# A change to a kernel

A Trainium2 kernel in Tile for eight cores. Each change is traced through the code before it is run; then its result is given, and at the end why.

## The inputs

From the reference program:

~~~python
D_MODEL = 1024
BATCH = 1
SEQ = 1024
DEPTH = 1
MEM_LEN = 256
SB_HEADS = 8
SB_HEAD_DIM = D_MODEL // 16
SB_WIDTH = SB_HEADS * SB_HEAD_DIM
SB_BLOCK = 128
RET_HEADS = 4
RET_QK_DIM = D_MODEL // 8
RET_V_DIM = 2 * RET_QK_DIM
RET_QK_WIDTH = RET_HEADS * RET_QK_DIM
RET_V_WIDTH = RET_HEADS * RET_V_DIM
RET_CHUNK = 128
ROPE_BASE = 10000.0
N_BRANCHES = 2
OFF_SB_Q = 0
OFF_SB_K = OFF_SB_Q + SB_WIDTH
OFF_SB_V = OFF_SB_K + SB_WIDTH
OFF_RET_Q = OFF_SB_V + SB_WIDTH
OFF_RET_K = OFF_RET_Q + RET_QK_WIDTH
OFF_RET_V = OFF_RET_K + RET_QK_WIDTH
OFF_RET_G = OFF_RET_V + RET_V_WIDTH
OFF_GATE = OFF_RET_G + RET_V_WIDTH
IN_WIDTH = OFF_GATE + N_BRANCHES * D_MODEL
MEM_HEADS = 4
MEM_HEAD_DIM = D_MODEL // MEM_HEADS
FFN_HIDDEN = -(-8 * D_MODEL // (3 * 256)) * 256
DN_ALPHA = (2.0 * DEPTH) ** 0.25
DN_BETA = (8.0 * DEPTH) ** -0.25
LN_EPS = 1e-5
kernel_name = "hybrid_stickbreak_retention_deepnorm"
_drawn_inputs = setup_float32
def setup_float32(seed: int = 0) -> dict:
    key = jax.random.key(0)
    ks = jax.random.split(key, 24)
    nrm = lambda k, shape: jax.random.normal(k, shape, jnp.float32)
    def dense(k, fan_in, fan_out, scale=1.0):
        return nrm(k, (DEPTH, fan_in, fan_out)) * (fan_in ** -0.5) * scale
    gain = lambda k: 1.0 + 0.02 * nrm(k, (DEPTH, D_MODEL))
    bias = lambda k, n: 0.02 * nrm(k, (DEPTH, n))
    col_scale = jnp.concatenate([
        jnp.ones((OFF_SB_V,), jnp.float32),
        jnp.full((SB_WIDTH,), DN_BETA, jnp.float32),
        jnp.ones((2 * RET_QK_WIDTH,), jnp.float32),
        jnp.full((RET_V_WIDTH,), DN_BETA, jnp.float32),
        jnp.ones((RET_V_WIDTH + N_BRANCHES * D_MODEL,), jnp.float32)])
    mem_kv_scale = jnp.concatenate([jnp.ones((D_MODEL,), jnp.float32),
                                    jnp.full((D_MODEL,), DN_BETA, jnp.float32)])
    return {
        "x": nrm(ks[0], (BATCH, SEQ, D_MODEL)),
        "mem": nrm(ks[1], (BATCH, MEM_LEN, D_MODEL)),
        "w_in": dense(ks[2], D_MODEL, IN_WIDTH) * col_scale,
        "b_gate": bias(ks[3], N_BRANCHES * D_MODEL),
        "w_sb_o": dense(ks[4], SB_WIDTH, D_MODEL),
        "w_ret_o": dense(ks[5], RET_V_WIDTH, D_MODEL),
        "w_mix_o": dense(ks[6], D_MODEL, D_MODEL, DN_BETA),
        "ln1_g": gain(ks[7]),
        "ln1_b": bias(ks[8], D_MODEL),
        "w_mem_q": dense(ks[9], D_MODEL, D_MODEL),
        "w_mem_kv": dense(ks[10], D_MODEL, 2 * D_MODEL) * mem_kv_scale,
        "w_mem_o": dense(ks[11], D_MODEL, D_MODEL, DN_BETA),
        "ln2_g": gain(ks[12]),
        "ln2_b": bias(ks[13], D_MODEL),
        "w_ffn_in": dense(ks[14], D_MODEL, 2 * FFN_HIDDEN, DN_BETA),
        "w_ffn_out": dense(ks[15], FFN_HIDDEN, D_MODEL, DN_BETA),
        "ln3_g": gain(ks[16]),
        "ln3_b": bias(ks[17], D_MODEL),
    }
def setup_float32(seed=0):
    import zlib
    import numpy as np
    out = dict(_drawn_inputs(seed))
    spreads = {}
    factors = {'b_gate': 38.346,
     'ln1_g': 7.769,
     'ln1_b': 8.092,
     'ln2_g': 7.929,
     'ln2_b': 7.542,
     'ln3_g': 8.162,
     'ln3_b': 8.212}
    for name, (base, spread) in spreads.items():
        noise = np.random.default_rng([zlib.crc32(name.encode()), seed]).standard_normal(out[name].shape)
        drawn = base * np.exp(spread * noise) if base else spread * noise
        out[name] = __import__('jax').numpy.asarray(drawn.astype(out[name].dtype))
    for name, factor in factors.items():
        out[name] = (out[name] * factor).astype(out[name].dtype)
    return out
def setup_inputs():
    return {k: jnp.asarray(v).astype(jnp.bfloat16) for k, v in setup_float32(0).items()}
~~~

## The kernel

This version passes the check below. Parts that the changes do not touch are left out, as marked.

~~~python
import math
import ml_dtypes
import numpy as np
import concourse.bass as bass
from concourse import mybir
from concourse.libnrt import PhysicalAddress, get_dma_mask_from_physical, logical_to_physical_core_id
BF = mybir.dt.bfloat16
F32 = mybir.dt.float32
ACT = mybir.ActivationFunctionType
ALU = mybir.AluOpType
AX = mybir.AxisListType
ALPHA = 2.0 ** 0.25
EPS = 1e-5
GROUPS = [list(range(8))]
def input_shard_spec():
    return {}
def _chip(arm):
    base = arm.logical - arm.logical % 8
    return arm.logical % 8, [logical_to_physical_core_id(base + r, arm.node_id_4, trn_type="TRN2") for r in range(8)]
def _engines(src, dsts, per):
    free, got = 0xFFFF, {}
    for d in sorted(dsts, key=lambda d: bin(get_dma_mask_from_physical(src, d)).count("1")):
        ok = [e for e in range(16) if (free & get_dma_mask_from_physical(src, d)) >> e & 1][:per]
        assert len(ok) == per
        got[d] = sum(1 << e for e in ok)
        free &= ~got[d]
    return got
def _send_all(tc, cc, sem, pieces_of):
    for arm in tc.SwitchCoreId([mybir.EngineType.Pool]):
        rank, phys = _chip(arm)
        masks = _engines(phys[rank], phys, 2)
        transfers = []
        for r in range(8):
            pa = PhysicalAddress.from_phys(phys[r])
            transfers.append(bass.RemoteDMATransfer(
                dma_engine_mask=masks[phys[r]],
                pieces=[([a], [bass.Dst(b, rid=pa.rid, pnc=pa.pnc, write_sem=sem.sem)]) for a, b in pieces_of(rank, r)],
            ))
        cc.remote_dma_fused(transfers)
def _send_pair(tc, cc, sem, pieces):
    for arm in tc.SwitchCoreId([mybir.EngineType.Pool]):
        rank, phys = _chip(arm)
        peer = phys[rank ^ 1]
        pa = PhysicalAddress.from_phys(peer)
        cc.remote_dma_fused([bass.RemoteDMATransfer(
            dma_engine_mask=_engines(phys[rank], [peer], 8)[peer],
            pieces=[([a], [bass.Dst(b, rid=pa.rid, pnc=pa.pnc, write_sem=sem.sem)]) for a, b in pieces])])
    cc.wait_inc(sem, 8, acquire=[b for _, b in pieces])
def _consts():
    bf = ml_dtypes.bfloat16
    i = np.arange(128)
    ident = np.eye(128, dtype=np.float32)
    maskneg = np.where(i[None, :] >= i[:, None], -1e30, 0.0)
    mask01 = (i[None, :] >= i[:, None]).astype(np.float32)
    ones = np.ones((128, 128), np.float32)
    hi = np.float32(bf(ALPHA))
    lo = np.float32(bf(ALPHA - float(hi)))
    misc = np.concatenate([ident, maskneg, ones / 1024, ones / 256, ident * hi, ident * lo], 1).astype(bf)
    half = 64
    inv = (1.0 / (np.float32(10000.0) ** (np.arange(half, dtype=np.float32) / np.float32(half)))).astype(np.float32)
    ang = (np.arange(1024, dtype=np.float32)[:, None] * inv[None, :]).astype(np.float32)
    cos = np.cos(ang).T
    sin = np.sin(ang).T
    rope = np.concatenate([np.concatenate([cos, cos], 0), np.concatenate([sin, -sin], 0)], 1).astype(bf)
    lg = np.log1p(-np.exp2(-5.0 - np.arange(4, dtype=np.float64)))
    pos = np.arange(1024, dtype=np.float64)
    ksc = np.exp(lg[:, None] * (512.0 - pos)[None, :]) * (128.0 ** -0.5)
    ksc = ksc.reshape(4, 8, 128).transpose(0, 2, 1).astype(np.float32)
    isc = np.exp(lg[:, None] * (pos - 512.0)[None, :]).astype(bf)
    dec = np.where(mask01 > 0, np.exp(lg[:, None, None] * (i[None, None, :] - i[None, :, None])), 0.0) * (128.0 ** -0.5)
    return misc, rope, ksc, isc, dec.astype(np.float32)
def kernel(tc, ins, outs):
# ... lines 73 to 80 left out
    PE, AC = mybir.EngineType.PE, mybir.EngineType.Activation
# ... lines 82 to 85 left out
    w_in_k = kt(w_in)
    pid = nc.sync.partition_id()
    head2 = pid // 2
    half = pid % 2
    tl = tc.sbuf_pool(name="tl", bufs=1)
    ra = tc.sbuf_pool(name="ringA", bufs=10)
    pp = tc.psum_pool(name="ps", bufs=1)
    with tl as tl, ra as ringA, pp as psp, tc.manual_schedule(engines={PE, AC}):
        def ps(shape, dt=F32, tag="g", bufs=4):
            return psp.tile(shape, dt, name="ps", tag=tag, bufs=bufs)
        def slot(ring):
            return ring.tile([128, 8, 512], BF, name="wr", tag="wr")
        def load_cols(ring, w_k, c0, n=512):
            t = slot(ring)
            nc.sync.dma_start(out=t[:, :, 0:n], in_=w_k[:, :, c0:c0 + n])
            return t
        def load_after(ins_, load):
            tc.add_manual_dep(load.ins, ins_.ins.name, mybir.DependencyInfo(mybir.DependencyClass.Sync, mybir.DependencyReason.DATA), reason="an exchange first")
        def copy(e, out, in_):
            return nc.scalar.copy(out, in_) if e == "A" else nc.vector.tensor_copy(out, in_)
        def transpose_rows(dst, src, e):
            p = ps([128, 8, 128], BF, "t", 2)
            for k in range(8):
                nc.tensor.transpose(p[:, k, :], src[:, k * 128:(k + 1) * 128], ident)
            return copy(e, dst, p[:])
        def lin1(w, src, mn=4):
            p = ps([128, 4, 128])
            for m in range(mn):
                for k in range(8):
                    nc.tensor.matmul(p[:, m, :], w[:, k, m * 128:(m + 1) * 128], src[:, k, :], start=k == 0, stop=k == 7)
            return p
        def linT(dst_fn, wch, src, kn=8):
            for hf in range(len(wch)):
                p = ps([128, 4, 128])
                for m in range(4):
                    for k in range(kn):
                        nc.tensor.matmul(p[:, m, :], wch[hf][:, k, m * 128:(m + 1) * 128], src[:, k, :], start=k == 0, stop=k == kn - 1)
                dst_fn(hf, p)
        nc.scalar.preload_act_table_set("sigmoid_and_others")
        sbT = tl.tile([128, 4, 128], BF, name="sbT")
        rtT = tl.tile([128, 8, 128], BF, name="rtT")
        kv = tl.tile([128, 8, 512], BF, name="kv")
        gate = tl.tile([128, 16, 128], BF, name="gate")
        sg = tl.tile([128, 8, 128], BF, name="sg")
        xoT = tl.tile([128, 8, 128], BF, name="xoT")
        vT = tl.tile([128, 48], F32, name="vT")
        nbg = tl.tile([128, 16], F32, name="nbg")
        epsc = tl.tile([128, 1], F32, name="epsc")
        nc.gpsimd.memset(epsc[:], EPS)
        ln3 = tl.tile([128, 2, 1024], BF, name="ln3")
        misc = tl.tile([128, 6, 128], BF, name="misc")
        ident, maskneg, mean1024, mean256, aI, aIlo = (misc[:, i, :] for i in range(6))
        with tc.sbuf_pool(name="p1", bufs=1) as p1:
            nc.sync.dma_start(out=misc[:], in_=misc_d[:, :].rearrange("p (a b) -> p a b", b=128))
            send_sb = p1.tile([64, 8, 128], BF, name="send_sb")
            send_rt = p1.tile([128, 8, 128], BF, name="send_rt")
            send_kv = p1.tile([128, 512], BF, name="send_kv")
            xT = p1.tile([128, 8, 1024], BF, name="xT")
            wsbqk = p1.tile([128, 8, 2, 64], BF, name="wsbqk")
            wvv = p1.tile([128, 8, 192], BF, name="wvv")
            wrqk = p1.tile([128, 8, 2, 128], BF, name="wrqk")
            xr = []
            for r in range(8):
                t = p1.tile([128, 1024], BF, name="xr", bufs=4)
                nc.sync.dma_start(out=t[:], in_=x[r * 128:(r + 1) * 128, :])
                xr.append(t)
                transpose_rows(xT[:, :, r * 128:(r + 1) * 128], t, "AV"[r % 2]) if r < 4 else None
                if r == 3:
                    for t in range(2):
                        nc.sync.dma_start(out=wsbqk[:, :, t, :], in_=w_in_k[:, :, bass.ds(pid * 64 + t * 512, 64)])
                    nc.sync.dma_start(out=wvv[:, :, 0:64], in_=w_in_k[:, :, bass.ds(pid * 64 + 1024, 64)])
                    nc.sync.dma_start(out=wvv[:, :, 64:192], in_=w_in_k[:, :, bass.ds(pid * 128 + 2560, 128)])
            for t in range(2):
                nc.sync.dma_start(out=wrqk[:, :, t, :], in_=w_in_k[:, :, bass.ds(head2 * 128 + 1536 + t * 512, 128)])
            rope = p1.tile([128, 2, 1024], BF, name="rope")
            nc.sync.dma_start(out=rope[:], in_=rope_d[:, :].rearrange("p (a b) -> p a b", a=2))
            ksc = p1.tile([128, 8], F32, name="ksc")
            nc.sync.dma_start(out=ksc[:], in_=ksc_d[bass.ds(head2, 1), :, :].rearrange("o p c -> (o p) c"))
            isc = p1.tile([128, 1024], BF, name="isc")
            nc.sync.dma_start(out=isc[:], in_=isc_d[bass.ds(head2, 1), :].broadcast_to([128, 1024]))
            dec = p1.tile([128, 128], F32, name="dec")
            nc.sync.dma_start(out=dec[:], in_=dec_d[bass.ds(head2, 1), :, :].rearrange("o p c -> (o p) c"))
            vecs = tl.tile([48, 128], BF, name="vecs")
# ... lines 169 to 171 left out
            for r in range(2):
                mr = p1.tile([128, 1024], BF, name="xr", bufs=4)
# ... lines 174 to 179 left out
            for t in range(2):
                nc.sync.dma_start(out=wmkv[:, :, t, :], in_=w_mkv_k[:, :, bass.ds(pid * 128 + t * 1024, 128)])
            xo = p1.tile([128, 1024], BF, name="xr", bufs=4)
            nc.sync.dma_start(out=xo[:], in_=x[bass.ds(pid * 128, 128), :])
            wg = [load_cols(ringA, w_in_k, 3584 + i * 512) for i in range(2)]
            wgates = [load_cols(ringA, w_in_k, 4608 + i * 512) for i in range(4)]
            qT = p1.tile([128, 1024], BF, name="qT")
            kT = p1.tile([128, 1024], BF, name="kT")
            nc.gpsimd.memset(qT[64:128, :], 0.0)
            nc.gpsimd.memset(kT[64:128, :], 0.0)
            vsb = p1.tile([128, 8, 64], BF, name="vsb")
            vrt = p1.tile([128, 8, 128], BF, name="vrt")
            def XT(r):
                transpose_rows(xT[:, :, r * 128:(r + 1) * 128], xr[r], "AV"[r % 2])
            def QK(c):
                p = ps([128, 512])
                for k in range(8):
                    nc.tensor.matmul(p[:], wsbqk[:, k, :, :], xT[:, k, c * 512:(c + 1) * 512], start=k == 0, stop=k == 7)
                nc.vector.tensor_scalar(qT[0:64, c * 512:(c + 1) * 512], p[0:64, :], 0.125, None, ALU.mult)
                nc.scalar.copy(kT[0:64, c * 512:(c + 1) * 512], p[64:128, :])
            def VV(r):
                p = ps([128, 2, 256])
                for j in range(2):
                    for k in range(8):
                        nc.tensor.matmul(p[:, j, 0:192], xT[:, k, (r + j) * 128:(r + j + 1) * 128], wvv[:, k, :], start=k == 0, stop=k == 7)
                nc.vector.tensor_copy(vsb[:, r:r + 2, :], p[:, :, 0:64])
                nc.scalar.copy(vrt[:, r:r + 2, :], p[:, :, 64:192])
            W, WT = {}, {}
            def Z(i):
                K = (i + 1) * 128
                beta = p1.tile([128, 1024], BF, name="beta", bufs=3)
                rem = p1.tile([128, 1024], F32, name="rem", bufs=3)
                for c in range(0, K, 512):
                    n = min(512, K - c)
                    last = c + n == K
                    p = ps([128, 512], F32, "z", 2)
                    nc.tensor.matmul(p[:, 0:n], qT[:, i * 128:(i + 1) * 128], kT[:, c:c + n], start=True, stop=not last)
                    if last:
                        nc.tensor.matmul(p[:, n - 128:n], ident, maskneg, start=False, stop=True)
                    nc.scalar.activation(rem[:, c:c + n], p[:, 0:n], ACT.Sigmoid, scale=-1.0)
                    nc.scalar.activation(beta[:, c:c + n], p[:, 0:n], ACT.Sigmoid)
                R = p1.tile([128, 1024], BF, name="R", bufs=3)
                nc.gpsimd.memset(R[:, K - 1:K], 1.0)
                nc.vector.tensor_tensor_scan(R[:, K - 2::-1], rem[:, K - 1:0:-1], rem[:, K - 1:0:-1], 1.0, ALU.mult, ALU.min)
                if i < 4 or i > 5:
                    nc.gpsimd.tensor_tensor(beta[:, 0:K], beta[:, 0:K], R[:, 0:K], ALU.mult)
                else:
                    nc.vector.tensor_tensor(beta[:, 0:K], beta[:, 0:K], R[:, 0:K], ALU.mult)
                W[i] = beta
            def T(i, e):
                p = ps([128, 8, 128], BF, "t", 2)
                for j in range(i + 1):
                    nc.tensor.transpose(p[:, j, :], W[i][:, j * 128:(j + 1) * 128], ident)
                wT = p1.tile([128, 8, 128], BF, name="wT", bufs=2)
                WT[i] = wT
                return copy(e, wT[:, 0:i + 1, :], p[:, 0:i + 1, :])
            def PV(i):
                po = ps([64, 128])
                for j in range(i + 1):
                    nc.tensor.matmul(po[:], vsb[:, j, :], WT[i][:, j, :], start=j == 0, stop=j == i)
                nc.vector.tensor_copy(send_sb[:, i, :], po[:])
            rq = p1.tile([128, 1024], BF, name="rq")
            rk = p1.tile([128, 1024], BF, name="rk")
            rqs = p1.tile([128, 1024], BF, name="rqs")
            def RP(t, c):
                dst = (rq, rk)[t]
                sl = slice(c * 512, (c + 1) * 512)
                p = ps([128, 512])
                for k in range(8):
                    nc.tensor.matmul(p[:], wrqk[:, k, t, :], xT[:, k, sl], start=k == 0, stop=k == 7)
                raw = p1.tile([128, 512], BF, name="rraw", bufs=2)
                nc.scalar.copy(raw[:], p[:])
                ta = p1.tile([128, 512], BF, name="ra", bufs=2)
                tb = p1.tile([128, 512], BF, name="rb", bufs=2)
                nc.vector.tensor_tensor(tb[0:64, :], raw[64:128, :], rope[64:128, 1, sl], ALU.mult)
                nc.vector.tensor_tensor(tb[64:128, :], raw[0:64, :], rope[0:64, 1, sl], ALU.mult)
                nc.gpsimd.tensor_tensor(ta[:], raw[:], rope[:, 0, sl], ALU.mult)
                nc.vector.tensor_tensor(dst[:, sl], ta[:], tb[:], ALU.add)
                if t == 0:
                    nc.gpsimd.tensor_tensor(rqs[:, sl], rq[:, sl], isc[:, sl], ALU.mult)
            krow = p1.tile([128, 8, 128], BF, name="krow")
            st = p1.tile([128, 8, 128], BF, name="st")
            state = p1.tile([128, 7, 128], BF, name="state")
            def KR():
                p = ps([128, 8, 128], BF, "t", 2)
                for j in range(7):
                    nc.tensor.transpose(p[:, j, :], rk[:, j * 128:(j + 1) * 128], ident)
                nc.vector.tensor_tensor(krow[:, 0:7, :], p[:, 0:7, :], ksc[:, 0:7].unsqueeze(2).broadcast_to([128, 7, 128]), ALU.mult)
            def SD(h):
                p = ps([128, 4, 128])
                for a in range(4):
                    n = h * 4 + a
                    nc.tensor.matmul(p[:, a, :], rk[:, n * 128:(n + 1) * 128], rq[:, n * 128:(n + 1) * 128], start=True, stop=True)
                nc.vector.tensor_tensor(st[:, h * 4:h * 4 + 4, :], p[:], dec[:].unsqueeze(1).broadcast_to([128, 4, 128]), ALU.mult)
            def SN():
                for h in range(2):
                    ns = range(4) if h == 0 else range(4, 7)
                    p = ps([128, 4, 128])
                    for n in ns:
                        for j in range(n + 1):
                            nc.tensor.matmul(p[:, n % 4, :], krow[:, j, :], vrt[:, j, :], start=j == 0, stop=j == n)
                    nc.scalar.copy(state[:, ns[0]:ns[-1] + 1, :], p[:, 0:len(ns), :])
            def RO(h):
                p = ps([128, 4, 128])
                for a in range(4):
                    n = h * 4 + a
                    nc.tensor.matmul(p[:, a, :], vrt[:, n, :], st[:, n, :], start=True, stop=n == 0)
                    if n:
                        nc.tensor.matmul(p[:, a, :], state[:, n - 1, :], rqs[:, n * 128:(n + 1) * 128], start=False, stop=True)
                copy("AV"[h], send_rt[:, h * 4:h * 4 + 4, :], p[:])
            def MT():
                return [transpose_rows(memT[:, :, r * 128:(r + 1) * 128], memr[r], "AV"[r]) for r in range(2)][1]
            def MK():
                p = ps([128, 512])
                for k in range(8):
                    nc.tensor.matmul(p[:, 0:256], wmkv[:, k, 0, :], memT[:, k, :], start=k == 0, stop=k == 7)
                for m in range(2):
                    for k in range(8):
                        nc.tensor.matmul(p[:, 256 + m * 128:384 + m * 128], memT[:, k, m * 128:(m + 1) * 128], wmkv[:, k, 1, :], start=k == 0, stop=k == 7)
                nc.vector.tensor_copy(send_kv[:], p[:])
            def xo_vecs():
                transpose_rows(xoT[:], xo, "A")
                pv = ps([128, 64], BF, "t", 2)
                nc.tensor.transpose(pv[:, 0:48], vecs[:], ident[0:48, 0:48])
                nc.vector.tensor_copy(vT[:], pv[:, 0:48])
                nc.vector.tensor_scalar(nbg[:], pv[:, 0:16], -1.0, None, ALU.mult)
            def G(hf, by_exp=False):
                p = lin1(wgates[hf], xoT)
                gs = gate[:, hf * 4:hf * 4 + 4, :]
                if not by_exp:
                    for m in range(4):
                        last = nc.scalar.activation(gate[:, hf * 4 + m, :], p[:, m, :], ACT.Sigmoid, bias=vT[:, hf * 4 + m:hf * 4 + m + 1])
                    return last
                e = tl.tile([128, 4, 128], F32, name="sgt")
                for m in range(4):
                    nc.scalar.activation(e[:, m, :], p[:, m, :], ACT.Exp, bias=nbg[:, hf * 4 + m:hf * 4 + m + 1], scale=-1.0)
                nc.scalar.activation(e[:], e[:], ACT.Ln, bias=1.0)
                nc.scalar.activation(gs, e[:], ACT.Exp, scale=-1.0)
            def SG(hf):
                p = lin1(wg[hf], xoT)
                t = tl.tile([128, 4, 128], F32, name="sgt")
                nc.scalar.activation(t[:], p[:], ACT.Sigmoid)
                nc.vector.tensor_tensor(sg[:, hf * 4:(hf + 1) * 4, :], p[:], t[:], ALU.mult)
            QK(0); VV(0); XT(4); Z(0); VV(2); XT(5); Z(1); XT(6); Z(2); XT(7); Z(3); T(0, "V"); QK(1); T(1, "A"); PV(0); VV(4); VV(6)
            Z(7); T(2, "V"); PV(1); RP(1, 0); T(3, "A"); PV(2); Z(6); PV(3); RP(1, 1); Z(5); MT(); T(7, "A"); RP(0, 0); PV(7); Z(4); MK()
            ca = tc.collective(replica_groups=GROUPS, shared_outs=[kv[:], sbT[:], rtT[:]], sems=2)
            cc = ca.__enter__()
            _send_all(tc, cc, cc.sems[0], lambda rank, r: [(send_kv[:], kv[:, rank, :])])
            cc.wait_inc(cc.sems[0], 16, acquire=[kv[:]])
            xo_vecs(); after_kv = T(6, "A"); RP(0, 1); PV(6); SG(0); KR(); T(5, "A"); SN(); SD(0); PV(5); SD(1); SG(1); T(4, "A"); RO(0); PV(4); RO(1)
            after_send = G(0)
            G(1)
            nc.scalar.preload_act_table_set("natural_log_exp_and_others")
            _send_all(tc, cc, cc.sems[1], lambda rank, r: [
                (send_rt[:, r, :], rtT[:, rank, :]),
                (send_sb[:, r, :], sbT[(rank % 2) * 64:(rank % 2) * 64 + 64, rank // 2, :])])
            cc.wait_inc(cc.sems[1], 16, acquire=[sbT[:], rtT[:]])
            ca.__exit__(None, None, None)
        with tc.sbuf_pool(name="tl2", bufs=1, reuse_waits="tile") as tl2, tc.sbuf_pool(name="ringB", bufs=7, reuse_waits="tile") as ringB:
            def a2(name):
                return tl2.tile([128, 8, 128], BF, name=name, tag="a2", bufs=6)
            def f2(name, shape):
                return tl2.tile(shape, F32, name=name, tag="f2" + str(math.prod(shape) // 65536), bufs=3)
            hT = tl2.tile([128, 2, 11, 128], BF, name="hT")
            wsbo_t = slot(ringA)
            wsbo = wsbo_t[:].rearrange("p (k h) c -> p k (h c)", h=2)
            load_after(after_kv, nc.sync.dma_start(out=wsbo, in_=kt(ins["w_sb_o"][0])))
            wro = [load_cols(ringA, kt(ins["w_ret_o"][0]), i * 512) for i in range(2)]
            wmix0 = slot(ringA)
            load_after(after_send, nc.sync.dma_start(out=wmix0[:], in_=kt(ins["w_mix_o"][0])[:, :, 0:512]))
            wmix = [wmix0, load_cols(ringA, kt(ins["w_mix_o"][0]), 512)]
            wmq = [load_cols(ringB, kt(ins["w_mem_q"][0]), i * 512) for i in range(2)]
            wmo = [load_cols(ringB, kt(ins["w_mem_o"][0]), i * 512) for i in range(2)]
# ... lines 353 to 364 left out
            for g in range(3):
                n = 4 if g < 2 else 3
                t = slot(order[6 + g])
                tv = t[:].rearrange("p (a h) c -> p a (h c)", h=2)
                nc.sync.dma_start(out=tv[:, 0:n, :], in_=ins["w_ffn_out"][0][bass.ds(half * 1408 + g * 512, n * 128), :].rearrange("(k p) c -> p k c", p=128))
                wfo.append(tv)
            def rstd_of(dst, var):
                nc.scalar.activation(dst, var, ACT.Ln, bias=epsc[:])
                nc.scalar.activation(dst, dst, ACT.Exp, scale=-0.5)
            rt2 = a2("rt2")
            nc.vector.tensor_tensor(rt2[:], rtT[:], rtT[:], ALU.mult)
            pm = ps([128, 4, 128], F32, "z", 2)
            pq = ps([128, 4, 128], F32, "z", 2)
            for src, p in ((rtT, pm), (rt2, pq)):
                for h in range(4):
                    for e in range(2):
                        nc.tensor.matmul(p[:, h, :], mean256, src[:, 2 * h + e, :], start=e == 0, stop=e == 1)
            msq = f2("msq", [128, 4, 128])
            nc.scalar.activation(msq[:], pm[:], ACT.Square)
            tn = tl2.tile([128, 4, 2, 128], F32, name="tn", tag="f4", bufs=2)
            bc2 = lambda a, n=4: a.unsqueeze(2).broadcast_to([128, n, 2, 128])
            r4 = rtT[:].rearrange("p (h e) c -> p h e c", e=2)
            nc.vector.tensor_tensor(tn[:], r4, bc2(pm[:]), ALU.subtract)
            var = f2("var", [128, 4, 128])
            nc.vector.tensor_tensor(var[:], pq[:], msq[:], ALU.subtract)
            rs = f2("rs", [128, 4, 128])
            rstd_of(rs[:], var[:])
            yr = a2("yr")
            tnf = tn[:].rearrange("p h e c -> p (h e) c")
            nc.vector.tensor_tensor(tnf, tnf, sg[:], ALU.mult)
            for hf in range(2):
                nc.vector.tensor_tensor(yr[:, 4 * hf:4 * hf + 4, :].rearrange("p (h e) c -> p h e c", e=2), tn[:, 2 * hf:2 * hf + 2], bc2(rs[:, 2 * hf:2 * hf + 2, :], 2), ALU.mult)
            G(2, True)
            G(3, True)
            mi = a2("mi")
            y_sb = tl2.tile([128, 8, 128], F32, name="ysb", tag="f4", bufs=2)
            linT(lambda hf, p: nc.vector.tensor_tensor(y_sb[:, hf * 4:(hf + 1) * 4, :], p[:], gate[:, hf * 4:(hf + 1) * 4, :], ALU.mult), [wsbo[:, :, 0:512], wsbo[:, :, 512:1024]], sbT, kn=4)
            def ret_out(hf, p):
                t = f2("rot", [128, 4, 128])
                for q in range(2):
                    s = slice(q * 2, q * 2 + 2)
                    ss = slice(hf * 4 + q * 2, hf * 4 + q * 2 + 2)
                    nc.vector.tensor_tensor(t[:, s, :], p[:, s, :], gate[:, 8 + ss.start:8 + ss.stop, :], ALU.mult)
                    nc.vector.tensor_tensor(mi[:, ss, :], y_sb[:, ss, :], t[:, s, :], ALU.add)
            linT(ret_out, wro, yr)
            def warm(n):
                p = ps([128, 512])
                for _ in range(n):
                    nc.tensor.matmul(p[:], ident, misc[:, 0:4, :], start=True, stop=True)
            def residual(src):
                p = [ps([128, 512], F32, "z", 2) for _ in range(2)]
                for k in range(8):
                    o = slice((k % 4) * 128, (k % 4 + 1) * 128)
                    nc.tensor.matmul(p[k // 4][:, o], src[:, k, :], aI, start=k % 4 == 0, stop=False, skip_group_check=True)
                    nc.tensor.matmul(p[k // 4][:, o], src[:, k, :], aIlo, start=False, stop=False, skip_group_check=True)
                return p
            def rows_mm(p, wch, src, ks, cs=(0, 1), last=False):
                for k in ks:
                    for c in cs:
                        nc.tensor.matmul(p[c][:], src[:, k, :], wch[c][:, k, :], start=False, stop=last and k == ks[-1], skip_group_check=True)
            def ln_stats(p, st6):
                mv = tl2.tile([128, 2], F32, name="mv")
                nc.vector.bn_aggr(mv[:], st6[:])
                rs = tl2.tile([128, 1], F32, name="rs3")
                rstd_of(rs[:], mv[:, 1:2])
                return mv, rs
            def rows_ln(dst, p, wch, src, gi, bi):
                st6 = tl2.tile([128, 2, nc.vector.BN_STATS_DIM], F32, name="st6")
                for c in range(2):
                    rows_mm(p, wch, src, (6, 7), (c,), True)
                    nc.vector.bn_stats(st6[:, c, :], p[c][:])
                warm(4)
                mv, rs = ln_stats(p, st6)
                nmr = tl2.tile([128, 1], F32, name="nmr")
                nc.vector.scalar_tensor_tensor(nmr[:], mv[:, 0:1], -1.0, rs[:], ALU.mult, ALU.mult)
                yb = a2("yb")[:].rearrange("p a b -> p (a b)")
                nc.vector.tensor_scalar(yb[:, 0:512], p[0][:], mv[:, 0:1], rs[:, 0:1], ALU.subtract, ALU.mult)
                nc.scalar.activation(yb[:, 512:1024], p[1][:], ACT.Identity, scale=rs[:, 0:1], bias=nmr[:, 0:1])
                for c in range(2):
                    t = ps([128, 4, 128], BF, "t", 2)
                    for m in range(4):
                        nc.tensor.transpose(t[:, m, :], yb[:, (c * 4 + m) * 128:(c * 4 + m + 1) * 128], ident)
                    for m in range(4):
                        k = c * 4 + m
                        g, b = vT[:, gi + k:gi + k + 1], vT[:, bi + k:bi + k + 1]
                        if c:
                            nc.scalar.activation(dst[:, k, :], t[:, m, :], ACT.Identity, scale=g, bias=b)
                        else:
                            nc.vector.tensor_scalar(dst[:, k, :], t[:, m, :], g, b, ALU.mult, ALU.add)
            KORD = (0, 4, 1, 5, 2, 6, 3, 7)
            def cols_mm(banks, per, w_of, src, after):
                M = len(banks) * per
                for k in KORD[:4]:
                    for m in range(M):
                        nc.tensor.matmul(banks[m // per][:, m % per, :], w_of(m, k), src[:, k, :], start=k == 0 and m % per == 0, stop=False, skip_group_check=True)
                for m in range(M):
                    for k in KORD[4:]:
                        nc.tensor.matmul(banks[m // per][:, m % per, :], w_of(m, k), src[:, k, :], start=False, stop=k == 7, skip_group_check=True)
                    after(m)
            x1T = a2("x1T")
            px = residual(xoT)
            rows_mm(px, wmix, mi, range(6))
            rows_ln(x1T, px, wmix, mi, 16, 24)
            mq = a2("mq")
            P = a2("P")[:].rearrange("p (a b) c -> p a (b c)", b=2)
            pT = a2("pT")[:].rearrange("p (a b) c -> p a b c", b=2)
            oT = a2("oT")
            mx = tl2.tile([128, 4], F32, name="mx")
            nmx = tl2.tile([128, 4], F32, name="nmx")
            sm = tl2.tile([128, 4], F32, name="sm")
            rc = tl2.tile([128, 4], F32, name="rc")
            def scores(h):
                p = ps([128, 256])
                for d in range(2):
                    nc.tensor.matmul(p[:], mq[:, 2 * h + d, :], kv[:, 2 * h + d, 0:256], start=d == 0, stop=d == 1)
                hs = slice(h, h + 1)
                nc.vector.reduce_max(mx[:, hs], p[:], AX.X)
                nc.vector.tensor_scalar(nmx[:, hs], mx[:, hs], -0.0625, None, ALU.mult)
                pe = f2("pe", [128, 256])
                nc.scalar.activation(pe[:], p[:], ACT.Exp, bias=nmx[:, hs], scale=0.0625, accum_out=sm[:, hs])
                nc.vector.reciprocal(rc[:, hs], sm[:, hs])
                nc.vector.tensor_scalar(P[:, h, :], pe[:], rc[:, hs], None, ALU.mult)
            def probs_t(h):
                p = ps([128, 2, 128], BF, "t", 2)
                for m in range(2):
                    nc.tensor.transpose(p[:, m, :], P[:, h, m * 128:(m + 1) * 128], ident)
                copy("AV"[h % 2], pT[:, h, :, :], p[:])
            def mem_o(h):
                p = ps([128, 2, 128])
                for e in range(2):
                    for m in range(2):
                        nc.tensor.matmul(p[:, e, :], kv[:, 2 * h + e, 256 + m * 128:384 + m * 128], pT[:, h, m, :], start=m == 0, stop=m == 1)
                copy("VA"[h % 2], oT[:, 2 * h:2 * h + 2, :], p[:])
            mqp = [ps([128, 2, 128]) for _ in range(4)]
            def mq_out(m):
                if m % 2:
                    copy("AV"[m // 2 % 2], mq[:, m - 1:m + 1, :], mqp[m // 2][:])
                if m in (3, 5):
                    scores((m - 3) // 2)
# ... lines 504 to 521 left out
            ev = [slot(ringB) for _ in range(2)]
            cx = tc.collective(replica_groups=GROUPS, shared_outs=[xpT[:], got, ev[0][:], ev[1][:]], sems=4)
            cc = cx.__enter__()
            _send_pair(tc, cc, cc.sems[0], [(x2T[:], xpT[:])])
            def ffn_act(o, g, p, n=2):
                t = tl2.tile([128, 2, 128], F32, name="fsi", bufs=2)
                nc.scalar.activation(t[:, 0:n, :], p[:, 0:n, :], ACT.Silu)
                nc.vector.tensor_tensor(hT[:, o, 2 * g:2 * g + n, :], t[:, 0:n, :], p[:, n:2 * n, :], ALU.mult)
            nc.scalar.preload_act_table_set("silu_and_others")
            for o, src in ((0, x2T), (1, xpT)):
                pf = [ps([128, 4, 128]) for _ in range(2)]
                cols_mm(pf, 4, lambda m, k: wfi[m // 4][:, k, (m % 4) * 128:(m % 4 + 1) * 128], src, lambda m: ffn_act(o, m // 4, pf[m // 4]) if m % 4 == 3 else None)
                for g in range(2, 6):
                    ffn_act(o, g, lin1(wfi[g], src, 4 if g < 5 else 2), 2 if g < 5 else 1)
            nc.scalar.preload_act_table_set("natural_log_exp_and_others")
            py = residual(x2T)
            pp_ = [ps([128, 512]) for _ in range(2)]
            part = a2("part")[:].rearrange("p a b -> p (a b)")
            def ffn_out(o, p, c, ks, first, last):
                for k in ks:
                    nc.tensor.matmul(p[c][:], hT[:, o, k, :], wfo[k // 4][:, k % 4, c * 512:(c + 1) * 512], start=first and k == 0, stop=last and k == ks[-1], skip_group_check=True)
# ... lines 543 to 546 left out
            st6 = tl2.tile([128, 2, nc.vector.BN_STATS_DIM], F32, name="st6")
# ... lines 548 to 554 left out
            yz = tl2.tile([128, 1024], F32, name="yz", tag="f4", bufs=2)
# ... lines 556 to 561 left out
            for arm in tc.SwitchCoreId([mybir.EngineType.Pool]):
                rank, phys = _chip(arm)
                if rank == 0:
                    n = sum(bin(get_dma_mask_from_physical(phys[r], phys[0])).count("1") for r in range(1, 8))
                    for c in range(2):
                        cc.wait_inc(cc.sems[2 + c], n, acquire=[ev[c][:]])
                else:
                    pa = PhysicalAddress.from_phys(phys[0])
# ... lines 570 to 579 left out
~~~

## The check

Each version is built for the chip and then run in the instruction-level simulator with its race detector on. The run must end, and the outputs must be finite and agree with the reference within bounds. A version can fail by a data race, a semaphore race, a deadlock, NaN or inf, wrong values, a read of memory that it has not written, or a refusal by the build. The simulator fills memory that was never written with NaN and refuses most reads of bytes that still belong to an earlier tile. Tile gives a tile its slot at its first write; tiles of one tag take their slots in the order in which the code first writes them, while other ready work may be reordered; a deadlock over slots is found when the kernel is built.

## Change 1, to the kernel above

~~~diff
--- before.py
+++ after.py
@@ -37,6 +37,15 @@
                 pieces=[([a], [bass.Dst(b, rid=pa.rid, pnc=pa.pnc, write_sem=sem.sem)]) for a, b in pieces_of(rank, r)],
             ))
         cc.remote_dma_fused(transfers)
+def _send_qk(tc, cc, sem, src, dst):
+    for arm in tc.SwitchCoreId([mybir.EngineType.Pool]):
+        rank, phys = _chip(arm)
+        to = [phys[rank], phys[rank ^ 1]]
+        masks = _engines(phys[rank], to, 8)
+        cc.remote_dma_fused([bass.RemoteDMATransfer(
+            dma_engine_mask=masks[d],
+            pieces=[([src], [bass.Dst(dst[:, rank % 2, :], rid=PhysicalAddress.from_phys(d).rid, pnc=PhysicalAddress.from_phys(d).pnc, write_sem=sem.sem)])]) for d in to])
+    cc.wait_inc(sem, 16, acquire=[dst[:]])
 def _send_pair(tc, cc, sem, pieces):
     for arm in tc.SwitchCoreId([mybir.EngineType.Pool]):
         rank, phys = _chip(arm)
@@ -53,9 +62,7 @@
     maskneg = np.where(i[None, :] >= i[:, None], -1e30, 0.0)
     mask01 = (i[None, :] >= i[:, None]).astype(np.float32)
     ones = np.ones((128, 128), np.float32)
-    hi = np.float32(bf(ALPHA))
-    lo = np.float32(bf(ALPHA - float(hi)))
-    misc = np.concatenate([ident, maskneg, ones / 1024, ones / 256, ident * hi, ident * lo], 1).astype(bf)
+    misc = np.concatenate([ident, maskneg, ones / 1024, ones / 256, ], 1).astype(bf)
     half = 64
     inv = (1.0 / (np.float32(10000.0) ** (np.arange(half, dtype=np.float32) / np.float32(half)))).astype(np.float32)
     ang = (np.arange(1024, dtype=np.float32)[:, None] * inv[None, :]).astype(np.float32)
@@ -132,31 +139,42 @@
         nbg = tl.tile([128, 16], F32, name="nbg")
         epsc = tl.tile([128, 1], F32, name="epsc")
         nc.gpsimd.memset(epsc[:], EPS)
+        epsa = tl.tile([128, 1], F32, name="epsa")
+        nc.gpsimd.memset(epsa[:], EPS / ALPHA ** 2)
         ln3 = tl.tile([128, 2, 1024], BF, name="ln3")
-        misc = tl.tile([128, 6, 128], BF, name="misc")
-        ident, maskneg, mean1024, mean256, aI, aIlo = (misc[:, i, :] for i in range(6))
+        misc = tl.tile([128, 4, 128], BF, name="misc")
+        ident, maskneg, mean1024, mean256 = (misc[:, i, :] for i in range(4))
+        IA = 1.0 / ALPHA
         with tc.sbuf_pool(name="p1", bufs=1) as p1:
             nc.sync.dma_start(out=misc[:], in_=misc_d[:, :].rearrange("p (a b) -> p a b", b=128))
             send_sb = p1.tile([64, 8, 128], BF, name="send_sb")
             send_rt = p1.tile([128, 8, 128], BF, name="send_rt")
             send_kv = p1.tile([128, 512], BF, name="send_kv")
+            send_qk = p1.tile([128, 1024], BF, name="send_qk")
             xT = p1.tile([128, 8, 1024], BF, name="xT")
             wsbqk = p1.tile([128, 8, 2, 64], BF, name="wsbqk")
             wvv = p1.tile([128, 8, 192], BF, name="wvv")
-            wrqk = p1.tile([128, 8, 2, 128], BF, name="wrqk")
+            wrqk = p1.tile([128, 8, 128], BF, name="wrqk")
+            idle = p1.tile([128, 512], BF, name="idle")
+            nc.vector.memset(idle[:], 0.0)
+            pw = ps([128, 512])
+            def warm0(n):
+                for _ in range(n):
+                    nc.tensor.matmul(pw[:], idle[:, 0:128], idle[:], start=True, stop=True)
+            warm0(5)
             xr = []
             for r in range(8):
                 t = p1.tile([128, 1024], BF, name="xr", bufs=4)
                 nc.sync.dma_start(out=t[:], in_=x[r * 128:(r + 1) * 128, :])
                 xr.append(t)
                 transpose_rows(xT[:, :, r * 128:(r + 1) * 128], t, "AV"[r % 2]) if r < 4 else None
+                warm0(1) if r < 4 else None
                 if r == 3:
                     for t in range(2):
                         nc.sync.dma_start(out=wsbqk[:, :, t, :], in_=w_in_k[:, :, bass.ds(pid * 64 + t * 512, 64)])
                     nc.sync.dma_start(out=wvv[:, :, 0:64], in_=w_in_k[:, :, bass.ds(pid * 64 + 1024, 64)])
                     nc.sync.dma_start(out=wvv[:, :, 64:192], in_=w_in_k[:, :, bass.ds(pid * 128 + 2560, 128)])
-            for t in range(2):
-                nc.sync.dma_start(out=wrqk[:, :, t, :], in_=w_in_k[:, :, bass.ds(head2 * 128 + 1536 + t * 512, 128)])
+            nc.sync.dma_start(out=wrqk[:], in_=w_in_k[:, :, bass.ds(head2 * 128 + half * 512 + 1536, 128)])
             rope = p1.tile([128, 2, 1024], BF, name="rope")
             nc.sync.dma_start(out=rope[:], in_=rope_d[:, :].rearrange("p (a b) -> p a b", a=2))
             ksc = p1.tile([128, 8], F32, name="ksc")
@@ -182,7 +200,6 @@
             xo = p1.tile([128, 1024], BF, name="xr", bufs=4)
             nc.sync.dma_start(out=xo[:], in_=x[bass.ds(pid * 128, 128), :])
             wg = [load_cols(ringA, w_in_k, 3584 + i * 512) for i in range(2)]
-            wgates = [load_cols(ringA, w_in_k, 4608 + i * 512) for i in range(4)]
             qT = p1.tile([128, 1024], BF, name="qT")
             kT = p1.tile([128, 1024], BF, name="kT")
             nc.gpsimd.memset(qT[64:128, :], 0.0)
@@ -238,25 +255,24 @@
                 for j in range(i + 1):
                     nc.tensor.matmul(po[:], vsb[:, j, :], WT[i][:, j, :], start=j == 0, stop=j == i)
                 nc.vector.tensor_copy(send_sb[:, i, :], po[:])
-            rq = p1.tile([128, 1024], BF, name="rq")
-            rk = p1.tile([128, 1024], BF, name="rk")
+            rqk = p1.tile([128, 2, 1024], BF, name="rqk")
+            rq, rk = rqk[:, 0, :], rqk[:, 1, :]
             rqs = p1.tile([128, 1024], BF, name="rqs")
-            def RP(t, c):
-                dst = (rq, rk)[t]
+            def RP(c):
                 sl = slice(c * 512, (c + 1) * 512)
                 p = ps([128, 512])
                 for k in range(8):
-                    nc.tensor.matmul(p[:], wrqk[:, k, t, :], xT[:, k, sl], start=k == 0, stop=k == 7)
+                    nc.tensor.matmul(p[:], wrqk[:, k, :], xT[:, k, sl], start=k == 0, stop=k == 7)
                 raw = p1.tile([128, 512], BF, name="rraw", bufs=2)
                 nc.scalar.copy(raw[:], p[:])
                 ta = p1.tile([128, 512], BF, name="ra", bufs=2)
                 tb = p1.tile([128, 512], BF, name="rb", bufs=2)
                 nc.vector.tensor_tensor(tb[0:64, :], raw[64:128, :], rope[64:128, 1, sl], ALU.mult)
                 nc.vector.tensor_tensor(tb[64:128, :], raw[0:64, :], rope[0:64, 1, sl], ALU.mult)
-                nc.gpsimd.tensor_tensor(ta[:], raw[:], rope[:, 0, sl], ALU.mult)
-                nc.vector.tensor_tensor(dst[:, sl], ta[:], tb[:], ALU.add)
-                if t == 0:
-                    nc.gpsimd.tensor_tensor(rqs[:, sl], rq[:, sl], isc[:, sl], ALU.mult)
+                nc.vector.tensor_tensor(ta[:], raw[:], rope[:, 0, sl], ALU.mult)
+                return nc.vector.tensor_tensor(send_qk[:, sl], ta[:], tb[:], ALU.add)
+            def RQS():
+                nc.vector.tensor_tensor(rqs[:], rq, isc[:], ALU.mult)
             krow = p1.tile([128, 8, 128], BF, name="krow")
             st = p1.tile([128, 8, 128], BF, name="st")
             state = p1.tile([128, 7, 128], BF, name="state")
@@ -297,12 +313,14 @@
                     for k in range(8):
                         nc.tensor.matmul(p[:, 256 + m * 128:384 + m * 128], memT[:, k, m * 128:(m + 1) * 128], wmkv[:, k, 1, :], start=k == 0, stop=k == 7)
                 nc.vector.tensor_copy(send_kv[:], p[:])
-            def xo_vecs():
+            def XO():
                 transpose_rows(xoT[:], xo, "A")
+            def VECS():
                 pv = ps([128, 64], BF, "t", 2)
                 nc.tensor.transpose(pv[:, 0:48], vecs[:], ident[0:48, 0:48])
                 nc.vector.tensor_copy(vT[:], pv[:, 0:48])
                 nc.vector.tensor_scalar(nbg[:], pv[:, 0:16], -1.0, None, ALU.mult)
+            wgates = [slot(ringA) for _ in range(4)]
             def G(hf, by_exp=False):
                 p = lin1(wgates[hf], xoT)
                 gs = gate[:, hf * 4:hf * 4 + 4, :]
@@ -320,13 +338,16 @@
                 t = tl.tile([128, 4, 128], F32, name="sgt")
                 nc.scalar.activation(t[:], p[:], ACT.Sigmoid)
                 nc.vector.tensor_tensor(sg[:, hf * 4:(hf + 1) * 4, :], p[:], t[:], ALU.mult)
-            QK(0); VV(0); XT(4); Z(0); VV(2); XT(5); Z(1); XT(6); Z(2); XT(7); Z(3); T(0, "V"); QK(1); T(1, "A"); PV(0); VV(4); VV(6)
-            Z(7); T(2, "V"); PV(1); RP(1, 0); T(3, "A"); PV(2); Z(6); PV(3); RP(1, 1); Z(5); MT(); T(7, "A"); RP(0, 0); PV(7); Z(4); MK()
-            ca = tc.collective(replica_groups=GROUPS, shared_outs=[kv[:], sbT[:], rtT[:]], sems=2)
+            QK(0); VV(0); XT(4); Z(0); VV(2); XT(5); Z(1); XT(6); Z(2); XT(7); Z(3); T(0, "V"); QK(1); VECS(); T(1, "A"); PV(0); RP(0); RP(1)
+            ca = tc.collective(replica_groups=GROUPS, shared_outs=[rqk[:], kv[:], sbT[:], rtT[:]], sems=3)
             cc = ca.__enter__()
+            _send_qk(tc, cc, cc.sems[2], send_qk[:], rqk)
+            Z(7); T(2, "V"); PV(1); VV(4); after_qk = T(3, "A"); PV(2); Z(6); VV(6); PV(3); Z(5); MT(); T(7, "A"); MK()
+            for i in range(4):
+                load_after(after_qk, nc.sync.dma_start(out=wgates[i][:], in_=w_in_k[:, :, 4608 + i * 512:5120 + i * 512]))
             _send_all(tc, cc, cc.sems[0], lambda rank, r: [(send_kv[:], kv[:, rank, :])])
             cc.wait_inc(cc.sems[0], 16, acquire=[kv[:]])
-            xo_vecs(); after_kv = T(6, "A"); RP(0, 1); PV(6); SG(0); KR(); T(5, "A"); SN(); SD(0); PV(5); SD(1); SG(1); T(4, "A"); RO(0); PV(4); RO(1)
+            RQS(); PV(7); Z(4); XO(); after_kv = T(6, "A"); SG(0); KR(); PV(6); SD(0); T(5, "A"); SD(1); SN(); PV(5); SG(1); T(4, "A"); RO(0); PV(4); RO(1)
             after_send = G(0)
             G(1)
             nc.scalar.preload_act_table_set("natural_log_exp_and_others")
@@ -368,13 +389,20 @@
                 tv = t[:].rearrange("p (a h) c -> p a (h c)", h=2)
                 nc.sync.dma_start(out=tv[:, 0:n, :], in_=ins["w_ffn_out"][0][bass.ds(half * 1408 + g * 512, n * 128), :].rearrange("(k p) c -> p k c", p=128))
                 wfo.append(tv)
-            def rstd_of(dst, var):
-                nc.scalar.activation(dst, var, ACT.Ln, bias=epsc[:])
+            def rstd_of(dst, var, eps):
+                nc.scalar.activation(dst, var, ACT.Ln, bias=eps[:])
                 nc.scalar.activation(dst, dst, ACT.Exp, scale=-0.5)
+            def residual(src):
+                p = [ps([128, 512], F32, "z", 2) for _ in range(2)]
+                for k in range(8):
+                    o = slice((k % 4) * 128, (k % 4 + 1) * 128)
+                    nc.tensor.matmul(p[k // 4][:, o], src[:, k, :], ident, start=k % 4 == 0, stop=False, skip_group_check=True)
+                return p
+            px = residual(xoT)
             rt2 = a2("rt2")
             nc.vector.tensor_tensor(rt2[:], rtT[:], rtT[:], ALU.mult)
-            pm = ps([128, 4, 128], F32, "z", 2)
-            pq = ps([128, 4, 128], F32, "z", 2)
+            pm = ps([128, 4, 128])
+            pq = ps([128, 4, 128])
             for src, p in ((rtT, pm), (rt2, pq)):
                 for h in range(4):
                     for e in range(2):
@@ -388,7 +416,7 @@
             var = f2("var", [128, 4, 128])
             nc.vector.tensor_tensor(var[:], pq[:], msq[:], ALU.subtract)
             rs = f2("rs", [128, 4, 128])
-            rstd_of(rs[:], var[:])
+            rstd_of(rs[:], var[:], epsc)
             yr = a2("yr")
             tnf = tn[:].rearrange("p h e c -> p (h e) c")
             nc.vector.tensor_tensor(tnf, tnf, sg[:], ALU.mult)
@@ -398,26 +426,19 @@
             G(3, True)
             mi = a2("mi")
             y_sb = tl2.tile([128, 8, 128], F32, name="ysb", tag="f4", bufs=2)
-            linT(lambda hf, p: nc.vector.tensor_tensor(y_sb[:, hf * 4:(hf + 1) * 4, :], p[:], gate[:, hf * 4:(hf + 1) * 4, :], ALU.mult), [wsbo[:, :, 0:512], wsbo[:, :, 512:1024]], sbT, kn=4)
+            linT(lambda hf, p: nc.vector.scalar_tensor_tensor(y_sb[:, hf * 4:(hf + 1) * 4, :], p[:], IA, gate[:, hf * 4:(hf + 1) * 4, :], ALU.mult, ALU.mult), [wsbo[:, :, 0:512], wsbo[:, :, 512:1024]], sbT, kn=4)
             def ret_out(hf, p):
                 t = f2("rot", [128, 4, 128])
                 for q in range(2):
                     s = slice(q * 2, q * 2 + 2)
                     ss = slice(hf * 4 + q * 2, hf * 4 + q * 2 + 2)
-                    nc.vector.tensor_tensor(t[:, s, :], p[:, s, :], gate[:, 8 + ss.start:8 + ss.stop, :], ALU.mult)
+                    nc.vector.scalar_tensor_tensor(t[:, s, :], p[:, s, :], IA, gate[:, 8 + ss.start:8 + ss.stop, :], ALU.mult, ALU.mult)
                     nc.vector.tensor_tensor(mi[:, ss, :], y_sb[:, ss, :], t[:, s, :], ALU.add)
             linT(ret_out, wro, yr)
             def warm(n):
                 p = ps([128, 512])
                 for _ in range(n):
                     nc.tensor.matmul(p[:], ident, misc[:, 0:4, :], start=True, stop=True)
-            def residual(src):
-                p = [ps([128, 512], F32, "z", 2) for _ in range(2)]
-                for k in range(8):
-                    o = slice((k % 4) * 128, (k % 4 + 1) * 128)
-                    nc.tensor.matmul(p[k // 4][:, o], src[:, k, :], aI, start=k % 4 == 0, stop=False, skip_group_check=True)
-                    nc.tensor.matmul(p[k // 4][:, o], src[:, k, :], aIlo, start=False, stop=False, skip_group_check=True)
-                return p
             def rows_mm(p, wch, src, ks, cs=(0, 1), last=False):
                 for k in ks:
                     for c in cs:
@@ -426,7 +447,7 @@
                 mv = tl2.tile([128, 2], F32, name="mv")
                 nc.vector.bn_aggr(mv[:], st6[:])
                 rs = tl2.tile([128, 1], F32, name="rs3")
-                rstd_of(rs[:], mv[:, 1:2])
+                rstd_of(rs[:], mv[:, 1:2], epsa)
                 return mv, rs
             def rows_ln(dst, p, wch, src, gi, bi):
                 st6 = tl2.tile([128, 2, nc.vector.BN_STATS_DIM], F32, name="st6")
@@ -462,7 +483,6 @@
                         nc.tensor.matmul(banks[m // per][:, m % per, :], w_of(m, k), src[:, k, :], start=False, stop=k == 7, skip_group_check=True)
                     after(m)
             x1T = a2("x1T")
-            px = residual(xoT)
             rows_mm(px, wmix, mi, range(6))
             rows_ln(x1T, px, wmix, mi, 16, 24)
             mq = a2("mq")
@@ -494,7 +514,10 @@
                 for e in range(2):
                     for m in range(2):
                         nc.tensor.matmul(p[:, e, :], kv[:, 2 * h + e, 256 + m * 128:384 + m * 128], pT[:, h, m, :], start=m == 0, stop=m == 1)
-                copy("VA"[h % 2], oT[:, 2 * h:2 * h + 2, :], p[:])
+                if h % 2:
+                    nc.scalar.activation(oT[:, 2 * h:2 * h + 2, :], p[:], ACT.Copy, scale=IA)
+                else:
+                    nc.vector.tensor_scalar(oT[:, 2 * h:2 * h + 2, :], p[:], IA, None, ALU.mult)
             mqp = [ps([128, 2, 128]) for _ in range(4)]
             def mq_out(m):
                 if m % 2:
@@ -526,7 +549,7 @@
             def ffn_act(o, g, p, n=2):
                 t = tl2.tile([128, 2, 128], F32, name="fsi", bufs=2)
                 nc.scalar.activation(t[:, 0:n, :], p[:, 0:n, :], ACT.Silu)
-                nc.vector.tensor_tensor(hT[:, o, 2 * g:2 * g + n, :], t[:, 0:n, :], p[:, n:2 * n, :], ALU.mult)
+                nc.vector.scalar_tensor_tensor(hT[:, o, 2 * g:2 * g + n, :], t[:, 0:n, :], IA, p[:, n:2 * n, :], ALU.mult, ALU.mult)
             nc.scalar.preload_act_table_set("silu_and_others")
             for o, src in ((0, x2T), (1, xpT)):
                 pf = [ps([128, 4, 128]) for _ in range(2)]
~~~

### Trace

1. The diff, hunk by hunk.
 - `_send_qk`: a new exchange to self and peer, 8 engines each, with a wait for 16.
 - `_consts`: misc drops from six blocks to four.
 - tl: `epsa` is new and `misc` is [128,4,128].
 - p1: `send_qk` and `idle` are new and `wrqk` is halved. `pw` (tag g) serves `warm0`. There is one `wrqk` load at `head2 * 128 + half * 512 + 1536`.
 - `wgates` become bare slots, loaded later behind `after_qk`.
 - `rqk` replaces rq and rk. RP writes `send_qk`, and `RQS` is split off.
 - `xo_vecs` becomes XO and VECS. The schedule is reordered, and the collective opens earlier with `sems=3`.
 - `rstd_of` takes eps. `residual` uses ident only and runs early, and pm and pq move to tag g.
 - IA scales y_sb, ret_out, oT and hT. LN eps is `epsa`.

2. `_send_qk` counts. Rank 0 sends to phys[0] and phys[1], and rank 1 sends to phys[1] and phys[0]. `_engines(..., 8)` gives each destination 8 disjoint engines out of 0xFFFF. Could sem 2 receive anything but 16? A core hears from itself (8) and its peer (8), giving 16. No other transfer of this collective names `cc.sems[2]`: kv uses 0, and rt/sb uses 1. The existing pair send counts 8 for 8 engines, which is the same unit. Whether the self mask offers 8 engines beside the peer's depends on a library function that is not printed. The peer's 8 are already proven by `_send_pair`, and the sort takes the narrower mask first.

3. Which bytes arrive? For rank 5, head2=2 and half=1, so the columns start at 256+512+1536=2304. OFF_RET_K is 2048, so this is head 2 of K. Rank 4 takes 1792, head 2 of Q. The destination is `dst[:, rank % 2, :]`, so Q lands in row 0 and K in row 1, which matches `rq, rk = rqk[:, 0, :], rqk[:, 1, :]`. Ranks 4 and 5 share head2, so both need the same pair. The source [128,1024] equals the destination row. All of rqk is acquired before RQS, KR and SD read it.

4. Was `send_qk` fully written? RP(0) writes columns 0:512 and RP(1) writes 512:1024, both before `_send_qk`. RP reads xT 0..1023, and XT(4..7) come before it. `wrqk[:, k, :]` is [128,128], so the output is 128 x 512. The vector operands `raw[64:128]` and `rope[64:128]` start in one quadrant, and so do `ta` and `tb`. The rope tables are the same for q and k. The key scale enters through `ksc` and `dec`, as before. RQS covers both halves of isc.

5. Is `send_qk` reused by tl2 while its DMA still reads it? The peer's Pool meets its sem 2 wait, needing this core's 8 increments, before it reaches its sems[1] send. The wait of 16 on sems[1] here needs that send. The last exchange therefore implies that the qk transfer has landed, on top of whatever the collective's exit does.

6. Slots in the new order.
 - beta (3): Z(0), Z(1), Z(2), then Z(3) waits for T(0). T(0) follows Z(3)'s matmuls on PE, but PE does not wait for the beta slot; only ACT's activation does. z has 2 banks and one chunk is used, so PE reaches T(0).
 - Z(7) takes T(1)'s slot, Z(6) T(2)'s, Z(5) T(3)'s and Z(4) T(7)'s. Each T stands earlier in the code.
 - wT (2): T(0), T(1), PV(0), T(2), PV(1), T(3), PV(2), PV(3), T(7), PV(7), T(6), PV(6), T(5), PV(5), T(4), PV(4). At most two are live.

7. vsb reads after VV moved: PV(0) and PV(1) need rows 0 and 1 (VV(0)). PV(2) and PV(3) need up to 3 (VV(2)). PV(7) needs 7, and VV(6) precedes it. SN reads vrt 0..6 and krow from KR, both earlier. RO reads vrt to 7, st, state and rqs, all earlier.

8. PSUM tag t: XT(6), XT(7), T(0), VECS, T(1). VECS takes XT(7)'s bank, which a Vector copy frees. Its own readers are two Vector instructions that wait on nothing later. `vecs` is loaded before the memory rows (the load lies in left-out lines). vT and nbg persist in tl and are read first by G.

9. `pw` takes one of four g banks. `idle` is wholly memset before the matmuls. Each has `start=True`, the products are zero, and nothing reads them. After r=3 the bank is freed, so later g users can rotate. No data is missing.

10. `wgates`: slots come at first write. In ringA, `mslot` takes 0, wg 1-2, wgates 3-6, wsbo 7, wro 8-9, wmix0 needs the slot of `mslot`, freed by MK, and the next wmix needs wg[0], freed by SG(0). This is the same rotation. Could the SP queue block? `after_qk = T(3, "A")` returns an ACT copy whose inputs are loaded earlier: x, wsbqk and misc, and so are wvv, vecs and wrqk for the PE work in front of it. The cycle is absent. G(0) reads `wgates[0]` after its DMA, a tracked dependency.

11. Pool: the sem 2 wait holds later Pool work such as Z(7)'s product. The peer's send needs its RP(0) and RP(1), which precede Z(7) on PE. Neither core waits on the other's later work.

12. The early residual: px holds both z banks through the retention part. pm and pq are now g, and G, linT and warm are g; no z tile is printed in between. Bank bits: k=0 with start clears the bank and writes columns 0..127. k=1, 2 and 3 find clear bits and overwrite. rows_mm without start then adds over all 512. The result is finite and correct. g rotation: pm, pq, G(2), G(3), then linT reuses pm, freed by Square and the tn subtraction, neither behind linT.

13. Arithmetic: LN(αx+y) with eps equals LN(x+y/α) with eps/α². IA is on both y_sb and t, so mi is y/α. oT is scaled for even h (Vector) and odd h (ACT). hT carries one IA for every g and both o. `ln_stats` uses epsa, and the retention norm keeps epsc. The left-out lines with the later residuals and the final LN are unchanged by the diff; any call of `rstd_of` or `aI` there cannot be seen.

14. Operands: `scalar_tensor_tensor` has one PSUM input each time (p with gate, or t with p) and an immediate scalar, in the same argument order as nmr. The Trainium skill's PSUM page allows Vector at most one tensor input from PSUM, so this is legal. ACT Copy with a scale of p is a PSUM read and SBUF write, and Copy is in every table set as filler. `warm` reads misc 0:4, exactly the four blocks. The misc DMA has a=4, provided misc_d takes the array's shape (left out).

15. Space: p1 changes by +2048 (`send_qk`) +1024 (`idle`) -2048 (`wrqk`), and rqk equals rq+rk. tl changes by -1024+512... correction: six blocks are 1536 bytes and four are 1024, so -512, plus a small `epsa`. Net growth is about 0.5 KiB. The total cannot be formed, since lines 174 to 179 are out. PSUM stays 4+2+2=8 banks.

16. Weighing: no printed line gives a fault. The riskiest new access is the peer's write into `rqk`, read by RQS, KR and SD. It is closed by `shared_outs=[rqk[:], ...]` and `cc.wait_inc(sem, 16, acquire=[dst[:]])` with 8+8 increments. Remaining doubts are the self engine mask, the small growth in SBUF, and the unseen lines. The version is expected to pass.

Verdict before the run: it passes the check (chance of passing: 84 in 100).

### Result

The version passed the check.

## Why change 1 passed

A near version read memory that it had not written, or went out of bounds:

~~~text
concourse.bass_interp.WorkerFailure: Worker process crashed during simulation: 1 (exit code 1), 2 (exit code 1), 3 (exit code 1), 4 (exit code 1), 5 (exit code 1), 6 (exit code 1), 7 (exit code 1), 8 (exit code 1)
Worker 1 raised RuntimeError: Attempt to read data for sbuf tensor wr_245 (id: 55) accessed memory that's uninitialized
(The other workers' errors are in this exception's `raised`, and on stderr.)
~~~

From that version to this one:

~~~diff
--- before.py
+++ after.py
@@ -344,4 +344,6 @@
             _send_qk(tc, cc, cc.sems[2], send_qk[:], rqk)
             Z(7); T(2, "V"); PV(1); VV(4); after_qk = T(3, "A"); PV(2); Z(6); VV(6); PV(3); Z(5); MT(); T(7, "A"); MK()
+            for i in range(4):
+                load_after(after_qk, nc.sync.dma_start(out=wgates[i][:], in_=w_in_k[:, :, 4608 + i * 512:5120 + i * 512]))
             _send_all(tc, cc, cc.sems[0], lambda rank, r: [(send_kv[:], kv[:, rank, :])])
             cc.wait_inc(cc.sems[0], 16, acquire=[kv[:]])
@@ -361,6 +363,4 @@
                 return tl2.tile(shape, F32, name=name, tag="f2" + str(math.prod(shape) // 65536), bufs=3)
             hT = tl2.tile([128, 2, 11, 128], BF, name="hT")
-            for i in range(4):
-                load_after(after_qk, nc.sync.dma_start(out=wgates[i][:], in_=w_in_k[:, :, 4608 + i * 512:5120 + i * 512]))
             wsbo_t = slot(ringA)
             wsbo = wsbo_t[:].rearrange("p (k h) c -> p k (h c)", h=2)
~~~

The likeliest place to break was `wgates`. Change 1 turns it into bare tiles, `wgates = [slot(ringA) for _ in range(4)]`, filled later by `load_after(after_qk, nc.sync.dma_start(out=wgates[i][:], ...))`. `G(0)` and `G(1)` read `wgates[0]` and `wgates[1]` as matmul weights through `lin1`.

Here the loop that loads all four stands after `MK()` and before `_send_all` on `cc.sems[0]`, so the write comes before the read in the code. Tile tracks that as a read after a write and makes the matmuls wait for the DMA.

In the near version the same loop stood after `hT = tl2.tile(...)`, behind `G(0)` and `G(1)`. No earlier writer existed for their read to wait on, and `after_qk` only holds the DMA back; it holds no reader. Its message, "sbuf tensor wr_245 ... accessed memory that's uninitialized", names a `wr` tile. Likely it is `wgates[0]`, read first by `G(0)`; the message does not name the reader. Only the loop's position differs between the two versions.

The deciding rule comes from the code's order and the message: a tile's write must be issued in the code before its read, since dependencies follow code order. The passing kernel before the change loaded each `wgates` tile where it made it, in `load_cols`.

On a chip. No chip run of this version is shown, and a pass in the simulator leaves that open.

The trace in hindsight. The forecast was right. Step 10 decided it: "G(0) reads `wgates[0]` after its DMA", although step 16 ranked `rqk` as riskier.

Step 11, "the sem 2 wait holds later Pool work", is false: `cc.wait_inc` executes nothing by default, and later accesses of the acquired `rqk` wait for 16.

Step 5, "The peer's Pool meets its sem 2 wait", is false for the same reason. Data carries its conclusion: the peer's `send_rt` needs `RO`, which needs `rqs` and `st`, which need the acquired `rqk` and so this core's 8.

The pass settles, for the check, the self mask in step 2, the left-out `aI` and `rstd_of` uses and `misc_d` shape in steps 13 and 14, and the unformed SBUF total in step 15.

To carry over. When a load is split from its tile's creation and moved later, check that the DMA call stands in the code before the first reader of every tile it fills; a manual dependency that delays the load does not delay a reader traced earlier.
